# A change to a kernel

A Trainium2 kernel in raw Bass. Each change is traced through the code before it is run; then its result is given, and at the end why.

## The inputs

From the reference program:

~~~python
D_MODEL = 1024
BATCH = 1
SEQ = 512
DEPTH = 1
HEAD_DIM = 64
GRID_W = 64
NA_HEADS = 8
NA_KH = 8
NA_KW = 16
DIL_CONFIGS = ((128, 1), (512, 4), (2048, 16))
DIL_HEADS_PER_GROUP = 4
DIL_HEADS = DIL_HEADS_PER_GROUP * len(DIL_CONFIGS)
DIL_QBLOCK = 64
ROT_DIM = HEAD_DIM // 4
ROPE_THETA = 500000.0
D_FF = -(-8 * D_MODEL // (3 * 256)) * 256
EPS = 1e-6
NEG_INF = -1e30
WA = NA_HEADS * HEAD_DIM
WB = DIL_HEADS * HEAD_DIM
WB_OUT = DIL_HEADS_PER_GROUP * HEAD_DIM
W_IN = 3 * WA + 3 * WB + 2 * D_MODEL
f32 = jnp.float32
DEPTH_2 = 2
CTX_LEN = 256
N_MIXERS = 2
NORM_EPS = 1e-6
ATTN_HEADS = 16
ATTN_KV_HEADS = 4
HEAD_DIM_2 = D_MODEL // ATTN_HEADS
ATTN_GROUP = ATTN_HEADS // ATTN_KV_HEADS
Q_WIDTH = ATTN_HEADS * HEAD_DIM_2
KV_WIDTH = ATTN_KV_HEADS * HEAD_DIM_2
QKV_WIDTH = Q_WIDTH + 2 * KV_WIDTH
AXIS_DIM = HEAD_DIM_2 // 2
ROPE_THETA_2 = 10000.0
Q_BLOCK = 128
HGRN_WIDTH = D_MODEL
HGRN_EXPAND = 128
HGRN_HEADS = HGRN_WIDTH // HGRN_EXPAND
HGRN_DK = HGRN_EXPAND
def setup_inputs(seed=0):
    out = dict(first_inputs(seed))
    for name, value in second_inputs(seed + 1).items():
        if name != "x":
            out[name + "_2"] = value
    return out
def setup_inputs(seed=0):
    import zlib
    import numpy as np
    out = dict(_drawn_inputs(seed))
    spreads = {}
    factors = {'b_ada': 3.108,
     'g_norm1': 8.0,
     'g_norm2': 3.509,
     'b_gate': 8.0,
     'g_qa': 8.0,
     'g_ka': 8.0,
     'g_qb': 8.0,
     'g_kb': 8.0,
     'rpb': 8.0,
     'ctx_2': 4.189,
     'norm_mix_w_2': 3.746,
     'norm_ffn_w_2': 2.685,
     'attn_q_norm_2': 8.0,
     'attn_k_norm_2': 8.0,
     'hgrn_out_norm_2': 24.217}
    for name, (base, spread) in spreads.items():
        noise = np.random.default_rng([zlib.crc32(name.encode()), seed]).standard_normal(out[name].shape)
        drawn = base * np.exp(spread * noise) if base else spread * noise
        out[name] = __import__('jax').numpy.asarray(drawn.astype(out[name].dtype))
    for name, factor in factors.items():
        out[name] = (out[name] * factor).astype(out[name].dtype)
    return out
~~~

## The kernel

This version passes the check below. Parts that the changes do not touch are left out, as marked.

~~~python
from collections import namedtuple
from contextlib import ExitStack
import numpy as np
import concourse.bass as bass
from concourse import mybir
F32 = mybir.dt.float32
F32R = mybir.dt.float32r
BF16 = mybir.dt.bfloat16
U8 = mybir.dt.uint8
ALU = mybir.AluOpType
ACT = mybir.ActivationFunctionType
AX = mybir.AxisListType
NT = 512
NC = 256
TT = NT + NC
# ... lines 16 to 20 left out
USZ = 1024
# ... lines 22 to 25 left out
    ident = np.eye(128, dtype=np.float32)
# ... lines 27 to 59 left out
    mdl = np.zeros((128, 4, 768), np.float32)
# ... lines 61 to 67 left out
    masks = (mdl.reshape(128, 3072).view(np.uint32) >> 16).astype(np.uint16)
    masks = np.ascontiguousarray(masks).view(np.float32)
# ... lines 70 to 73 left out
        lo = (i // b) % 2 == 0
# ... lines 75 to 101 left out
    def __init__(self, ap, free=()):
        self.ap, self.rdy, self.free, self.busy = ap, [], list(free), False
class Ring:
    def __init__(self, aps, free=()):
        self.cells = [Cell(a, free) for a in aps]
        self.n = 0
    def peek(self):
        return self.cells[self.n % len(self.cells)]
    def next(self):
        c = self.cells[self.n % len(self.cells)]
        self.n += 1
        return c
# ... lines 114 to 117 left out
        self.T, self.cell, self.f, self.tok, self.late, self.apart = T, W["r"].next(), W["f"], [], [], []
        self.split, self.bank = 6, None
class Part:
    def __init__(self, c0, T, x, x_rdy, h):
        self.c0, self.T, self.x, self.x_rdy, self.h = c0, T, x, [list(t) for t in x_rdy], h
# ... lines 123 to 125 left out
        self.hi, self.lo, self.rdy, self.free = hi, lo, [], list(free)
Dma = namedtuple("Dma", "queue dst src waits name")
# ... lines 128 to 137 left out
Coef = namedtuple("Coef", "out scale gain t_mod")
Chunk = namedtuple("Chunk", "out terms first last waits t_done")
VCopy = namedtuple("VCopy", "on dst src t_mm t_free t_done")
# ... lines 141 to 151 stand in the diff
GSum = namedtuple("GSum", "s1 s2 hi lo t_in t_add t_free t_hi t_lo")
Resid = namedtuple("Resid", "x src gate n t_mm t_gate t_x t_done")
SiluF = namedtuple("SiluF", "src out t_mm t_free t_done")
# ... lines 155 to 181 left out
        self.eng, self.sems, self.seen = eng, sems, {}
    def wait_ge(self, *toks):
        most = {}
        for name, v in flat(toks):
            most[name] = max(most.get(name, 0), v)
        for name, v in most.items():
            if v > self.seen.get(name, 0):
                self.seen[name] = v
                self.eng.wait_ge(self.sems[name], v)
def build_program(nc, t_in, out):
    plan = []
    count, last = {}, {}
    def put(step):
        plan.append(type(step)(*map(frozen, step)))
    def tick(name, n=1):
        count[name] = count.get(name, 0) + n
        last[name[0]] = (name, count[name])
        return (name, count[name])
# ... lines 200 to 202 left out
    def dma(queue, dst, src, *waits, name=None):
        if name is None:
            name = f"d{len(dma_names)}"
        if name not in dma_names:
# ... lines 207 to 213 stand in the diff
        at = base[0]
        base[0] += (n * size + 31) // 32 * 32
        return place(name, [128, n], dt, at), at
    XL, _ = fixed("XL", 8 * NT)
    XC, XC_at = fixed("XC", 8 * NC)
    HLh, _ = fixed("HLh", 8 * NT, F32R)
    HLl, _ = fixed("HLl", 8 * NT, F32R)
# ... lines 221 to 226 left out
    CONST, _ = fixed("CONST", 640)
    COL, _ = fixed("COL", NCOLS)
    MOD1, _ = fixed("MOD1", 48)
    MOD2, _ = fixed("MOD2", 96)
    MOD3, _ = fixed("MOD3", 96)
    COEF, _ = fixed("COEF", 48)
    SMALL, _ = fixed("SMALL", 16)
    ROPE, _ = fixed("ROPE", 1024)
    LBS, _ = fixed("LBS", 40)
    AR = base[0]
    END = 229344
    ident, ones, bones, perm1, perm2 = (CONST[:, 128 * k:128 * k + 128] for k in range(5))
# ... lines 239 to 245 stand in the diff
    def give(b, *tok):
        b.free = list(flat(tok))
# ... lines 248 to 263 left out
    def getunit(src, rows, cols):
        u = Unit()
        u.key = (src, rows, cols)
        u.nk, u.n = len(rows), sum(n for _, n in cols)
        u.k, u.first_at, u.rel, u.rel_at = len(units), len(plan), None, None
        locate(u)
        shape = lambda t: t[:, 0:u.sz].rearrange("p (k n) -> p k n", k=u.nk)
        u.buf = RAW[u.k % NRAW][:, 0:u.sz]
        u.w, u.hi, u.lo = shape(RAW[u.k % NRAW]), shape(SHI[u.k % NSPL]), shape(SLO[u.k % NSPL])
        u.raw, u.on = f"d_raw{u.k % NRAW}", low_on[0]
        low_n[u.on] += 1
        u.tok = (u.on + "_lo", low_n[u.on])
# ... lines 276 to 284 left out
        u.key, u.nk, u.n = (src, m), 1, USZ
        locate(u)
        u.buf, u.raw = cell.ap, cell.raw
        u.t_free, u.at = list(cell.free), cell.at
# ... lines 289 to 293 left out
    def with_splits(steps):
        at, p = [], 0
# ... lines 296 to 307 left out
        at.sort(key=lambda q: q[0])
        done, n = [], 0
        for i, st in enumerate(steps):
# ... lines 311 to 321 left out
    work = [0.0]
    def arena(specs, free, end=END):
        at, rings = AR, {}
        for name, (n, cols, dt, size) in specs.items():
# ... lines 326 to 361 left out
        for _ in gen:
            pass
    def main_with(bg, main, every):
        for i, _ in enumerate(main, 1):
# ... lines 366 to 378 left out
        for _ in range(n):
# ... lines 380 to 407 left out
        cell.free, cell.at = [t], len(plan)
# ... lines 409 to 414 left out
    def mod(layer, part, k, ctxv=0):
# ... lines 416 to 424 left out
    def coef(layer, part, g, ctxv=0):
        c0 = 8 * (coef_n[0] % 6)
# ... lines 427 to 434 left out
        toks = []
# ... lines 436 to 456 left out
        s.free = [t_add]
        sq.tok = [t_add]
# ... lines 459 to 462 left out
        t_mm, t_ln, t_rs = tick("p_stat"), tick("a_ln"), tick("a_rs")
        out = a if sq.bank is None else b.ap
        put(Rstd(out, [(a, sq.tok)] + [(s.ap[:, 0:sq.T], t) for s, t in sq.apart], b.ap[:, 0:sq.T], b.free, t_mm, t_ln, t_rs))
        for s, _ in sq.apart:
# ... lines 467 to 475 left out
        r.free = [t1]
# ... lines 477 to 480 left out
        s.free = [t2, t3]
        h_rdy[k] = [t2, t3]
    def proj(u, c0, parts):
        toks = []
        for o, h, rdy, t_free in parts:
# ... lines 486 to 496 left out
    def accum(us_of, hid, parts, stats=()):
# ... lines 498 to 552 left out
    def headnorm(sq, bank, src, t_mm, T, gain, W, dst, t_dfree, views=None):
# ... lines 554 to 561 left out
        s.free = [t2]
        give(b2, t3)
        r.free = [t5]
        give(bank, t5)
        return t5
    def roped(n, t_n, T, perm, W, dst, t_dfree, t_rope, dview=None, xview=None):
# ... lines 568 to 574 left out
        n.free = [t9]
        r2.free = [t9]
        return t9
    flipv = [0]
    def vproj(src, c0, ntok, lhs, dst, dtok, dfree):
        ua = [getunit(src, ktiles(4 * a, 4), seg(c0, 256)) for a in range(2)]
        for i in range(ntok):
# ... lines 582 to 597 left out
            on = "a" if flipv[0] else "v"
# ... lines 599 to 602 left out
            yield
    flip = [0]
# ... lines 605 to 651 stand in the diff
                    toks[h].append(t2)
# ... lines 653 to 686 stand in the diff
        n = len(pairs)
        for i in range(n + 4):
            turn, read = 0 <= i - 2 < n, 0 <= i - 3 < n
            if turn:
                shares(pairs[i - 2])
            turns = s2(pairs[i - 2]) if turn else iter(())
            for _ in turns:
# ... lines 694 to 700 stand in the diff
                finish(pairs[i - 3][0], *done)
                if "done" in pairs[i - 3][1]:
                    emitted.add(pairs[i - 3][1]["done"])
# ... lines 704 to 710 left out
    def out_split(o, t_o, src, hi, lo, t_free):
        t1, t2 = tick("a_ohi"), tick("g_olo")
        put(OutSplit(src, hi, lo, t_o, t_free, t1, t2))
        o.free = [t1, t2]
        return [t1, t2]
    def gates(layer, part, ctxv=0):
# ... lines 717 to 725 left out
    def projected(src, cols, srcs):
        if (src, cols) in ready:
# ... lines 728 to 732 left out
        toks = yield from proj(u, 0, [(b.ap[:, 0:T], hh, rdy, b.free) for b, (c0, T, hh, rdy) in zip(bs, srcs)])
# ... lines 734 to 756 left out
    def normed_part(part, st, cf, t_cf, shift, W, hfree, scaled=None):
        W = {"f": scaled or W["f"]}
        rs = rstd(st)
        yield
        late = None
# ... lines 762 to 768 left out
    def turnover(us, wide, hid, accs, others, norm_of, keys, wait):
        side, starts, now = [], [], 0
        st = accs[-1][2]
        st.late, st.split = [st.f.cells.pop() for _ in range(3)], 5
# ... lines 773 to 789 left out
        for n, (part, gate, st) in enumerate(accs):
# ... lines 791 to 796 left out
        parts = others + [p for p, _, _ in accs]
        tiles = []
        for src, cols, ctx in keys:
            u = getunit(src, ktiles(0, 8), cols)
            tiles.append((u, take(), take() if ctx else None))
        done = {}
        for part in parts:
# ... lines 804 to 825 left out
        for (src, cols, ctx), (u, bl, bc) in zip(keys, tiles):
# ... lines 827 to 830 left out
    def joined(lats, ctx=None):
# ... lines 832 to 844 left out
    c_at = END - 3 * 4 * USZ
# ... lines 846 to 863 left out
    t_eps, t_g8 = tick("v_eps", 2), tick("v_g8", 3)
    put(Setup(d_col))
# ... lines 866 to 874 stand in the diff
    obs = [[place(f"ob{n}{j}", [128, NT], F32R, XC_at + (4096, 0)[j] + 2048 * i)[:, :] for i, n in enumerate("hl")]
           for j in range(2)]
    oa = [(oah[:, NT * k:NT * k + NT], oal[:, NT * k:NT * k + NT]) for k in range(4)]
    ob = [tuple(o) for o in obs]
    oa_rdy, ob_rdy = [[] for _ in range(4)], [[] for _ in range(2)]
    MK = W["mk"].cells[0].ap
# ... lines 881 to 883 left out
    for i, c in enumerate(ada_cells + early):
        c.at = 6.5 + 0.01 * i
# ... lines 886 to 892 stand in the diff
    put(Table("natural_log_exp_and_others"))
    first_splits.append(len(plan))
# ... lines 895 to 898 left out
    def v_tiles(k):
        if k % 2 == 0:
            v_tiles.unit = getunit("w_in", ktiles(k, 2), seg(1024, 512))
        u, toks = v_tiles.unit, []
# ... lines 903 to 911 left out
    def started():
        o = COEF[:, 0:8]
        late = None
        def pair(k):
# ... lines 916 to 919 left out
        for k in range(8):
# ... lines 921 to 934 left out
            toks = v_tiles(k)
# ... lines 936 to 938 left out
    toks = started()
    t_first = mod_tok[(0, 15)]
    scores.cells[1].free = st.bank.free
    for c in (W["va"].cells + W["qa"].cells + W["vb"].cells + W["qb"].cells + W["e"].cells):
        c.free = [t_first]
    MK = W["mk"].cells[0].ap.bitcast(BF16)
    d_mask, d_rope = [], []
    for i, (b, t) in enumerate(zip(v_banks, toks)):
        on = "av"[i % 2]
# ... lines 948 to 954 left out
    scores.cells[0].free = [t_first, t_c1]
# ... lines 956 to 958 left out
    va = W["va"].cells[0].ap.rearrange("p (t n) -> p t n", t=4)
    va_tok = []
# ... lines 961 to 995 left out
    mdl = MK.rearrange("p (r n) -> p r n", r=4)
    windows = ((128, 256, 0), (0, 384, 256), (0, 256, 640))
    biases = {}
    def bias_load(n, t_free):
        if n < 24:
            c = W["bi"].next()
            k, h, wide = n % 6 // 2, 2 * (n // 6) + n % 2, windows[n % 6 // 2]
# ... lines 1003 to 1005 left out
    def bias_done(n, tok):
        W["bi"].cells[n % 5].free = [tok]
        bias_load(n + 5, tok)
    for n in range(5):
# ... lines 1010 to 1040 stand in the diff
    vb_tok = []
    v4 = [nc.dram_tensor(f"v4_{g}", [NT, 256], F32, kind="Internal").ap() for g in range(3)]
    v4_tok = {}
    def dl_values(g):
        toks = []
# ... lines 1046 to 1077 left out
                c.free = [c2.free for c2 in W["e"].cells]
        return e2.next()
    def dl_items(j):
# ... lines 1081 to 1087 stand in the diff
                    for g in range(3):
                        q, k = qb_cells[("q", g, j)], qb_cells[("k", g, j)]
                        o = (slice(0, 512), slice(512, 640), slice(640, 768))[g]
# ... lines 1091 to 1109 stand in the diff
            qb_cells[(w_, g, 0)] = W["qb"].cells[2 * g + (w_ == "k")]
    gated = {}
    def gate_proj(m, off, W):
# ... lines 1113 to 1144 left out
    dense += [dl_qk(0, g, w) for g in range(2) for w in "qk"]
    dense += [dl_values(2), dl_qk(0, 2, "q"), dl_turned(2), dl_qk(0, 2, "k")]
    dense += [after("na 3 done"), qb2_cells()]
# ... lines 1148 to 1154 stand in the diff
    def ctx_part(gate):
        return (NT, NC, gate, xc, xc_rdy)
    def merge(W, hid):
        for p in range(4):
            hs = [hid[(2 * p + q) % len(hid)] for q in range(2)]
# ... lines 1160 to 1202 left out
    def ffn(W, hid, li, srcs, accs):
        done = 0
        groups = [list(range(4 * g, min(4 * g + 4, FT))) for g in range(6)]
        pend = []
        def out_of(g):
            tiles = groups[g]
            def us(c0):
                wide = USZ // len(tiles)
# ... lines 1211 to 1244 left out
    blk = all_now()
    W = arena({"hh": (6, 512, F32R, 4), "hl": (6, 512, F32R, 4), "f": (4, 512, F32, 4), "r": (2, 512, F32, 4)}, blk, c_at)
# ... lines 1247 to 1249 left out
    cdump.free = blk
# ... lines 1251 to 1266 left out
        c.free = all_now()
    ctx = Part(NT, NC, xc, xc_rdy, hc)
    def ctx_norm(free):
        one, two = (c.ap for c in W["r"].cells)
        own = {"r": Ring([one[:, 0:256]], free), "f": Ring([two[:, 0:256], two[:, 256:512]], free)}
        st = Stats(NC, own)
# ... lines 1273 to 1279 left out
        for i, _ in enumerate(main):
# ... lines 1281 to 1286 left out
        c.free = all_now()
# ... lines 1288 to 1294 left out
             lambda p, st, f: normed_part(p, st, cf, t_cf, lambda k: (mod(1, 0, k, 0), mtok(1, k)), H2, hfree, f),
             [("qkv", c, True) for c in (*kcols, qcols(0))], 5)
# ... lines 1297 to 1304 stand in the diff
        if ("qkv", cols) in ready:
            (b1, b2), (t1, t2) = ready.pop(("qkv", cols))
# ... lines 1307 to 1338 left out
    v2 = W["v"].cells[0].ap.rearrange("p (t n) -> p t n", t=6)
    v2_tok = []
    kcells = W["k"].cells
    qcell = {}
    def qtile(i):
        qcell[i] = W["q"].next()
# ... lines 1345 to 1374 stand in the diff
    vals = vproj("qkv", 1280, 6, lhs_cat, lambda i: v2[:, i, :], v2_tok, blk)
    def some_of(gen, n):
        for _ in range(n):
# ... lines 1378 to 1400 left out
    def with_ctx(us, layer, part, norm_part, gain, at, keys, wait):
        H2, lats = halves(W), lat_halves()
        ctx = Part(NT, NC, xc, xc_rdy, hc)
# ... lines 1404 to 1411 left out
    W = arena({"hh": (6, TT, F32R, 4), "hl": (6, TT, F32R, 4), "f": (4, TT, F32, 4), "r": (2, 512, F32, 4)}, all_now(), c_at)
    hid = hids(W)
    def with_mask(main):
        for i, _ in enumerate(main):
# ... lines 1416 to 1424 left out
    blk = all_now()
    W = arena({"v": (1, 6 * 256, F32, 4), "xy": (4, 2 * TT, F32, 4), "kk": (2, TT, F32, 4), "q": (2, NT, F32, 4),
               "sg": (2, NT, F32, 4), "t": (2, TT + 1, F32, 4), "ek": (1, TT + 1, F32, 4), "eq": (1, NT, F32, 4),
               "R": (1, 2 * NT, F32, 4), "A": (1, NT, F32, 4), "kt": (1, TT + 1, F32, 4), "S": (4, 128, F32, 4),
               "f": (1, NT, F32, 4), "r": (1, NT, F32, 4), "hh": (2, NT, F32R, 4), "hl": (2, NT, F32R, 4),
               "pe": (4, 8, F32, 4), "de": (4, 8, F32, 4)}, blk)
# ... lines 1431 to 1434 left out
    HM = HMASK.rearrange("p (l n) -> p l n", l=7)
    t_zero = tick("v_zero")
    put(Zero(W["kt"].cells[0].ap[:, 0:1], blk, t_zero))
    H = {}
# ... lines 1439 to 1443 left out
        bs, toks = yield from projected("hin", seg(2048 + 1024 * d + 128 * h, 128), cat)
# ... lines 1445 to 1449 left out
        for b, t, (c0, T, _, _) in zip(bs, toks, cat):
# ... lines 1451 to 1479 left out
        bs, toks = yield from projected("hin", seg(128 * h, 128), cat[:1])
# ... lines 1481 to 1484 left out
        q.rdy = [t]
# ... lines 1486 to 1491 left out
        bs, toks = yield from projected("hin", seg(1024 + 128 * h, 128), cat[:1])
# ... lines 1493 to 1498 left out
        s.rdy = [t_s]
# ... lines 1500 to 1577 left out
    def hlevels(h, At, a_tok):
        q = H[("q", h)]
        cells = [H[(h, d)][0] for d in range(2)]
        done = {}
        def left(lv):
            b = 1 << lv
            n = NT // (2 * b)
            R = W["R"].next()
# ... lines 1586 to 1624 left out
    def hhead(h):
# ... lines 1626 to 1634 left out
        R = W["R"].next()
        t = tick("g_diag")
        put(DiagK(R.ap[:, 0:NT], kf.ap[:, 0:NT], kb.ap[:, 0:NT], [kf.rdy, kb.rdy], R.free, t))
        kf.free = [kf.rdy, t]
        kb.free = [kb.rdy, t]
# ... lines 1640 to 1649 left out
        R.free = [t1]
# ... lines 1651 to 1711 left out
    def hwo(h0, stats=()):
# ... lines 1713 to 1724 left out
        c.rdy = []
# ... lines 1726 to 1748 left out
    W = arena({"hh": (6, NT, F32R, 4), "hl": (6, NT, F32R, 4), "f": (4, NT, F32, 4), "r": (2, 512, F32, 4)}, all_now())
# ... lines 1750 to 1764 left out
    with ExitStack() as ctx:
        S = {}
        for n in [*count, "a_hi", "g_lo", "v_lo", *(f"d_raw{i}" for i in range(NRAW))]:
            S[n] = ctx.enter_context(nc.semaphore("s_" + n))
        block = ctx.enter_context(nc.Block())
# ... lines 1770 to 1784 left out
        def _(eng):
# ... lines 1786 to 1795 left out
            def split(st):
# ... lines 1797 to 1802 left out
            def rstd_(st):
# ... lines 1804 to 1806 left out
                eng.activation(st.acc, st.acc, ACT.Exp, scale=-0.5).then_inc(S["a_rs"], 1)
            def norm_a(st):
                a.wait_ge(st.t_done, st.t_bias, st.t_hfree)
                eng.activation(st.hi, st.out, ACT.Identity, bias=st.bias).then_inc(S["a_nhi"], 1)
            def vcopy(st):
                if st.on == "a":
                    a.wait_ge(st.t_mm, st.t_free)
                    eng.activation(st.dst, st.src, ACT.Copy).then_inc(S["a_vcopy"], 1)
# ... lines 1815 to 1817 left out
            def hnorm(st):
                a.wait_ge(st.t_mm, st.t_rfree, t_eps)
                eng.activation(st.r, st.bank, ACT.Ln, scale=1.0 / 64, bias=eps).then_inc(S["a_hln"], 1)
# ... lines 1821 to 1831 stand in the diff
                    eng.activation(st.p, st.bank[:, 0:128 * len(st.blocks)], ACT.Copy).then_inc(S["a_flip"], 1)
            def share(st):
                a.wait_ge(st.t_rec, st.t_dfree, d_const)
# ... lines 1835 to 1841 stand in the diff
            def gate(st):
                a.wait_ge(st.t_mm, st.t_free)
                eng.activation(st.out, st.src, ACT.Sigmoid, bias=st.bias).then_inc(S["a_gate"], 1)
            def gsum(st):
                a.wait_ge(st.t_add, st.t_free)
                eng.activation(st.hi, st.s1, ACT.Copy).then_inc(S["a_ghi"], 1)
# ... lines 1848 to 1850 left out
            def up(st):
                a.wait_ge(st.t_mul, st.t_free)
                eng.activation(st.hi, st.f, ACT.Copy).then_inc(S["a_uhi"], 1)
            def lowerb(st):
                a.wait_ge(("v_lb", 3))
                eng.activation(LB[:, 1:3, :], LB[:, 1:3, :], ACT.Exp).then_inc(S["a_lb"], 1)
# ... lines 1857 to 1877 left out
            def scan_k(st):
                a.wait_ge(st.t_in, st.t_free)
                if st.back == 0:
                    for i in st.tiles:
                        at = slice(128 * i, 128 * i + 128)
                        eng.activation(st.ek[:, at], st.y[:, at], ACT.Exp, scale=-1.0,
                                       bias=st.pend[:, i:i + 1]).then_inc(S["a_eke"], 1)
                else:
                    eng.activation(st.ek[:, 128:TT], st.y[:, 128:TT], ACT.Exp).then_inc(S["a_eke"], 1)
            def scan_q(st):
# ... lines 1888 to 1890 left out
                else:
                    for i in range(4):
                        at = slice(128 * i, 128 * i + 128)
                        eng.activation(st.eq[:, at], st.x[:, at], ACT.Exp, scale=-1.0,
                                       bias=st.pend[:, i:i + 1]).then_inc(S["a_eqe"], 1)
# ... lines 1896 to 1974 left out
        def _(eng):
# ... lines 1976 to 2003 left out
            def coef_(st):
                v.wait_ge(st.t_mod)
                eng.scalar_tensor_tensor(out=st.out, in0=st.scale, scalar=1.0, in1=st.gain, op0=ALU.add,
                                         op1=ALU.mult).then_inc(S["v_coef"], 1)
            def vcopy(st):
                if st.on == "v":
                    v.wait_ge(st.t_mm, st.t_free)
                    eng.tensor_copy(st.dst, st.src).then_inc(S["v_vcopy"], 1)
            def hnorm(st):
# ... lines 2013 to 2017 left out
                eng.scalar_tensor_tensor(out=d, in0=s, scalar=st.gain, in1=r, op0=ALU.mult,
                                         op1=ALU.mult).then_inc(S["v_head"], 1)
            def hrope(st):
# ... lines 2021 to 2035 stand in the diff
                    eng.tensor_copy(st.p, st.bank[:, 0:128 * len(st.blocks)]).then_inc(S["v_flip"], 1)
            def share(st):
                v.wait_ge(st.t_exp)
# ... lines 2039 to 2045 stand in the diff
            def gsum(st):
                v.wait_ge(st.t_in)
                eng.tensor_tensor(st.s1, st.s1, st.s2, ALU.add).then_inc(S["v_gsum"], 1)
                v.wait_ge(st.t_hi, st.t_add, st.t_free)
                eng.tensor_tensor(st.lo, st.s1, st.hi.bitcast(F32), ALU.subtract).then_inc(S["v_glo"], 1)
            def resid(st):
                v.wait_ge(st.t_mm, st.t_gate, st.t_x)
                eng.scalar_tensor_tensor(out=st.x, in0=st.src, scalar=st.gate, in1=st.x, op0=ALU.mult,
                                         op1=ALU.add).then_inc(S["v_res"], 1)
            def up(st):
                v.wait_ge(st.t_mm, st.t_silu)
                eng.tensor_tensor(st.f, st.f, st.src, ALU.mult).then_inc(S["v_up"], 1)
                v.wait_ge(st.t_hi, st.t_mul, st.t_free)
                eng.tensor_tensor(st.lo, st.f, st.hi.bitcast(F32), ALU.subtract).then_inc(S["v_ulo"], 1)
# ... lines 2060 to 2143 left out
        def _(eng):
# ... lines 2145 to 2161 left out
            def hnorm(st):
                p.wait_ge(st.t_sq, st.t_bank, d_const)
                eng.matmul(st.bank, bones, st.sq, start=True, stop=True).then_inc(S["p_head"], 1)
            def hrope(st):
                p.wait_ge(st.t_x, st.t_bank)
# ... lines 2167 to 2179 stand in the diff
                    i = eng.transpose(st.bank[:, 128 * j:128 * j + 128], e, ident)
# ... lines 2181 to 2192 stand in the diff
                for i in range(4):
                    s = slice(128 * i, 128 * i + 128)
                    x = eng.matmul(st.bank[:, s], st.r[:, s], st.q[:, s], start=True, stop=True)
                x.then_inc(S["p_diag"], 1)
            def scan_t(st):
                p.wait_ge(st.t_in, st.t_bank)
# ... lines 2199 to 2204 left out
            def scan_s(st):
                p.wait_ge(st.t_in, st.t_bank)
# ... lines 2207 to 2230 left out
def small_columns(x):
# ... lines 2232 to 2234 left out
    parts = {
# ... lines 2236 to 2244 left out
def bias_windows(rpb):
# ... lines 2246 to 2250 left out
    parts = []
# ... lines 2252 to 2272 left out
        _, rows, cols = u.key
# ... lines 2274 to 2288 left out
def arrays_of(inputs, units):
# ... lines 2290 to 2298 left out
    arrays["k_w"][:w.size] = w
    return {"in_" + k: np.ascontiguousarray(v) for k, v in arrays.items()}
# ... lines 2301 to 2307 stand in the diff
    return np.ascontiguousarray(y.T).reshape(1, 512, 1024)
~~~

## The check

Each version is built for the chip and then run in the instruction-level simulator with its race detector on. The run must end, and the outputs must be finite and agree with the reference within bounds. A version can fail by a data race, a semaphore race, a deadlock, NaN or inf, wrong values, a read of memory that it has not written, or a refusal by the build. The simulator fills memory that was never written with NaN and refuses most reads of bytes that still belong to an earlier tile.

## Change 1, to the kernel above

~~~diff
--- before.py
+++ after.py
@@ -141,11 +141,12 @@
 HSq = namedtuple("HSq", "src out t_mm t_free t_done")
 HNorm = namedtuple("HNorm", "sq bank n r src dst dview rview gain t_sq t_bank t_mm t_rfree t_ln t_rs t_dfree t_done")
 HRope = namedtuple("HRope", "perm x bank r2 sin cos dst dview xview t_x t_bank t_mm t_r2free t_rope t_sin t_cos t_dfree t_done")
-Score = namedtuple("Score", "mms ps e m mask t_q t_ps t_mm t_efree t_mfree t_mask t_max t_exp")
+Score = namedtuple("Score", "tiles t_q t_ps t_mm t_efree t_max t_exp")
+ScoreTile = namedtuple("ScoreTile", "mms ps e m mask t_mask t_mfree")
 Flip = namedtuple("Flip", "blocks bank p on t_exp t_bank t_mm t_pfree t_done")
 Share = namedtuple("Share", "m dg t_exp t_rec t_dfree t_done")
-Pv = namedtuple("Pv", "p nk bank values dg t_p t_v t_dg t_bank t_mm")
-OutNorm = namedtuple("OutNorm", "bank o t_mm t_free t_rb t_done")
+Pv = namedtuple("Pv", "tiles p bank values dg t_p t_v t_dg t_bank t_mm")
+OutNorm = namedtuple("OutNorm", "bank o n t_mm t_free t_rb t_done")
 OutSplit = namedtuple("OutSplit", "src hi lo t_in t_free t_hi t_lo")
 Gate = namedtuple("Gate", "src out bias t_mm t_free t_done")
 GMul = namedtuple("GMul", "sg src t_mm t_sg t_done")
@@ -207,7 +208,7 @@
             dma_names.append(name)
         put(Dma(queue, dst, src, list(waits), name))
         return tick(name, 16)
-    base = [16512]
+    base = [4224]
     def place(name, shape, dt, at):
         return nc.alloc_sbuf_tensor_at(name, shape, dt, offset=at)
     def fixed(name, n, dt=F32, size=4):
@@ -239,7 +240,7 @@
     MODS = (MOD1, MOD2, MOD3)
     PS = nc.alloc_psum_tensor("PS", [128, 8 * 512], F32)
     banks = [Cell(PS[:, 512 * i:512 * i + 512]) for i in range(8)]
-    scores = Ring([PS[:, 0:768], PS[:, 1024:1792]])
+    scores = Ring([PS[:, 0:1024], PS[:, 1024:2048]])
     free_banks = [4, 5, 6, 7]
     def take():
         return banks[free_banks.pop(0)]
@@ -605,47 +606,50 @@
     def attention(items, W, finish):
         st, exps, dgs = {}, {}, {}
         def s1(pair):
-            mms, t_q, used = [], [], []
+            sizes, t_q, used, tiles = pair[0]["sizes"], [], [], []
+            n = len(sizes)
             for it in pair:
-                mm, t = it["scores"]()
-                work[0] += 2 * sum(at.stop - at.start for at, _, _ in mm)
-                mms.append(mm)
+                mms, t = it["scores"]()
+                work[0] += 2 * sum(sizes)
                 t_q += t
-                used.append((it["e"](), W["m"].next(), scores.next()))
-            n = pair[0]["n"]
-            masks, t_mask = zip(*(it.get("mask", (None, None)) for it in pair))
-            t_mm, t_max, t_exp = tick("p_score", 2), tick("v_max", 2), tick("a_exp", 2)
-            put(Score(mms, [ps.ap[:, 0:n] for _, _, ps in used], [e.ap[:, 0:n] for e, _, _ in used],
-                      [m.ap for _, m, _ in used], masks, t_q, [ps.free for _, _, ps in used], t_mm,
-                      [e.free for e, _, _ in used], [m.free for _, m, _ in used], t_mask, t_max, t_exp))
-            for h, (it, (e, m, ps)) in enumerate(zip(pair, used)):
-                one = lambda t: (t[0], t[1] - 1 + h)
-                ps.free = [one(t_max) if masks[h] else one(t_exp)]
-                if "masked" in it:
-                    it["masked"](one(t_max))
-                st[id(it)] = (e, one(t_exp))
-                exps[id(it)] = (m, one(t_exp))
+                used.append((mms, it["e"](), scores.next()))
+            t_mm, t_max, t_exp = tick("p_score", 2 * n), tick("v_max", 2 * n), tick("a_exp", 2 * n)
+            one = lambda t, i, h: (t[0], t[1] - 2 * n + 1 + 2 * i + h)
+            t_efree = [e.free for _, e, _ in used]
+            t_ps = [ps.free for _, _, ps in used]
+            for it, (_, e, ps) in zip(pair, used):
+                st[id(it)], exps[id(it)] = (e, []), []
+            for i, size in enumerate(sizes):
+                at = sum(sizes[0:i])
+                for h, (it, (mms, e, ps)) in enumerate(zip(pair, used)):
+                    m, (mask, t_mask) = W["m"].next(), it["mask"](i)
+                    c0 = it["at"][i]
+                    tiles.append(ScoreTile(mms[i], ps.ap[:, c0:c0 + size], e.ap[:, at:at + size], m.ap, mask, t_mask, m.free))
+                    ps.free = [one(t_exp if mask is None else t_max, i, h)]
+                    st[id(it)][1].append(one(t_exp, i, h))
+                    exps[id(it)].append((m, one(t_exp, i, h)))
+                    it["masked"](i, one(t_max, i, h))
+            put(Score(tiles, t_q, t_ps, t_mm, t_efree, t_max, t_exp))
+            for it in pair:
                 it["scored_by"](t_mm)
         def s2(pair):
             es, t_es = zip(*(st[id(it)] for it in pair))
-            nk = pair[0]["n"] // 128
-            wide = W["pt"].peek().ap.shape[1] >= 2 * pair[0]["n"]
-            cells = [W["pt"].next()] * 2 if wide else [W["pt"].next(), W["pt"].next()]
-            at = (0, nk) if wide else (0, 0)
+            sizes = pair[0]["sizes"]
+            nk = sum(sizes) // 128
+            tile_of = [i for i, size in enumerate(sizes) for _ in range(size // 128)]
+            p = W["pt"].next()
             blocks = [(h, j) for h in range(2) for j in range(nk)]
-            step = 4 if wide else 3
             toks = [[], []]
-            for n0 in range(0, 2 * nk, step):
-                part = blocks[n0:n0 + step]
+            for n0 in range(0, 2 * nk, 4):
+                part = blocks[n0:n0 + 4]
                 hs = sorted({h for h, _ in part})
                 b = take()
                 flip[0] ^= 1
                 on = "a" if flip[0] else "v"
                 work[0] += 256 * len(part)
                 t_mm, t2 = tick("p_flip"), tick(on + "_flip")
-                p, (h0, j0) = cells[hs[0]], part[0]
-                dst = p.ap[:, 128 * (at[h0] + j0):128 * (at[h0] + j0 + len(part))]
-                put(Flip([es[h].ap[:, 128 * j:128 * j + 128] for h, j in part], b.ap, dst, on, [t_es[h] for h in hs],
+                dst = p.ap[:, 128 * n0:128 * (n0 + len(part))]
+                put(Flip([es[h].ap[:, 128 * j:128 * j + 128] for h, j in part], b.ap, dst, on, [t_es[h][tile_of[j]] for h, j in part],
                          b.free, t_mm, p.free, t2))
                 give(b, t2)
                 for h in hs:
@@ -653,34 +657,34 @@
                     es[h].free = [t_mm]
                 yield
             for h, it in enumerate(pair):
-                st[id(it)] = (cells[h], at[h], toks[h])
+                st[id(it)] = (p, h * nk, toks[h])
         def shares(pair):
             d, toks = W["dg"].next(), []
             for h, it in enumerate(pair):
-                m, t_exp = exps.pop(id(it))
-                t_rec, t = tick("v_rec"), tick("a_share")
-                put(Share(m.ap, d.ap[:, 64 * h:64 * h + 64], t_exp, t_rec, d.free, t))
-                m.free = [t]
-                toks.append(t)
+                for i, (m, t_exp) in enumerate(exps.pop(id(it))):
+                    t_rec, t = tick("v_rec"), tick("a_share")
+                    put(Share(m.ap, d.ap[:, 128 * i + 64 * h:128 * i + 64 * h + 64], t_exp, t_rec, d.free, t))
+                    m.free = [t]
+                    toks.append(t)
             d.rdy = toks
             dgs[id(pair[0])] = d
         def s3(pair):
             ps, at, toks = zip(*(st.pop(id(it)) for it in pair))
             d = dgs.pop(id(pair[0]))
-            nk = pair[0]["n"] // 128
-            b = take()
-            vals = [[it["values"](j) for j in range(nk)] for it in pair]
-            work[0] += 512 * nk + 256
+            counts = [size // 128 for size in pair[0]["sizes"]]
+            nk, b = sum(counts), take()
+            vals = [[it["values"](i, j) for i, c in enumerate(counts) for j in range(c)] for it in pair]
+            work[0] += 512 * nk + 256 * len(counts)
             t_mm = tick("p_pv")
-            put(Pv([p.ap[:, 128 * a:128 * (a + nk)] for p, a in zip(ps, at)], nk, b.ap, [[v for v, _ in vs] for vs in vals], d.ap, list(toks),
+            put(Pv(counts, [p.ap[:, 128 * a:128 * (a + nk)] for p, a in zip(ps, at)], b.ap, [[v for v, _ in vs] for vs in vals], d.ap, list(toks),
                    vals[0][0][1], d.rdy, b.free, t_mm))
             for c in (*ps, d):
                 c.free = [t_mm]
             return b, t_mm
-        def normed(b, t_mm):
+        def normed(n, b, t_mm):
             o = W["o"].next()
             t_rb, t = tick("a_rb"), tick("v_onorm")
-            put(OutNorm(b.ap, o.ap, t_mm, o.free, t_rb, t))
+            put(OutNorm(b.ap, o.ap[:, 0:n], n, t_mm, o.free, t_rb, t))
             give(b, t)
             return o, t
         pairs = [items[i:i + 2] for i in range(0, len(items), 2)]
@@ -694,7 +698,7 @@
                 yield
                 break
             if read:
-                done = normed(*s3(pairs[i - 3]))
+                done = normed(128 * len(pairs[i - 3][0]["sizes"]), *s3(pairs[i - 3]))
                 yield
             yield from turns
             if read:
@@ -866,9 +870,9 @@
     LB = LBS[:, :].rearrange("p (a k) -> p a k", a=5)
     l0, l1 = (COL[:, COLS[n][0]:COLS[n][0] + 8] for n in ("lb0", "lb1"))
     W = arena({"va": (1, 4 * 512, F32, 4), "qa": (4, 512, F32, 4), "vb": (1, 3 * 4 * 256, F32, 4),
-               "qb": (6, 512, F32, 4), "mk": (1, 1536, F32, 4), "bi": (5, 384, F32, 4), "e": (4, 384, F32, 4),
-               "f": (4, 512, F32, 4), "pt": (3, 768, F32, 4), "r": (2, 512, F32, 4), "o": (2, 128, F32, 4), "dg": (2, 128, F32, 4),
-               "m": (8, 8, F32, 4)}, [])
+               "qb": (6, 512, F32, 4), "mk": (1, 1536, F32, 4), "bi": (5, 384, F32, 4), "e": (4, 640, F32, 4),
+               "f": (4, 512, F32, 4), "pt": (2, 1536, F32, 4), "r": (2, 512, F32, 4), "o": (2, 256, F32, 4), "dg": (2, 256, F32, 4),
+               "m": (16, 8, F32, 4)}, [])
     qb2 = [place(f"qb2_{i}", [128, 512], F32, AR + 2048 * i)[:, :] for i in range(6)]
     oah = place("oah", [128, 4 * NT], F32R, HCh_at)
     oal = place("oal", [128, 4 * NT], F32R, HCl_at)
@@ -886,7 +890,7 @@
     loads = {m: ada_load(0, m, c) for m, c in zip(first, [None] * 2 + early)}
     st = Stats(NT, W)
     st.bank = Cell(PS[:, 1024:1536])
-    st.late, st.split = [*W["pt"].cells, *W["f"].cells], 1
+    st.late, st.split = [W["e"].cells[0], *W["pt"].cells, *W["f"].cells], 1
     first_splits = []
     for k in range(8):
         square(st, k, xl[k], xl_rdy[k])
@@ -1010,31 +1014,34 @@
         bias_load(n, t_first)
     def na_items(j):
         res = []
-        for t in range(4):
+        for two in range(2):
+            keys = ((0, 256), (0, 384)) if two == 0 else ((128, 384), (256, 256))
             for h in range(2):
-                k0, k1 = max(0, t - 1), min(3, t + 1)
-                n = 128 * (k1 - k0 + 1)
-                it = {"n": n, "t": t, "j": j, "h": h}
-                block = 6 * j + 2 * (0, 1, 1, 2)[t] + h
-                def scores(t=t, h=h, k0=k0, n=n, it=it, block=block):
+                it = {"sizes": [n for _, n in keys], "at": (0, 512), "two": two, "j": j}
+                block = lambda i, two=two, h=h: 6 * j + 2 * ((0, 1), (1, 2))[two][i] + h
+                def scores(two=two, h=h, keys=keys):
                     q, k = qa_cells[("q", j)], qa_cells[("k", j)]
-                    it["mask"] = biases[block]
                     p0 = 64 * h
-                    return [(slice(0, n), q.ap[p0:p0 + 64, 128 * t:128 * t + 128],
-                             k.ap[p0:p0 + 64, 128 * k0:128 * k0 + n])], [q.rdy, k.rdy]
-                def scored_by(tok, t=t, h=h):
-                    if t == 3 and h == 1:
+                    mms = []
+                    for i, (k0, n) in enumerate(keys):
+                        q0 = 128 * (2 * two + i)
+                        mms.append([(slice(0, n), q.ap[p0:p0 + 64, q0:q0 + 128], k.ap[p0:p0 + 64, k0:k0 + n])])
+                    return mms, [q.rdy, k.rdy]
+                def scored_by(tok, last=two == 1 and h == 1):
+                    if last:
                         qa_cells[("q", j)].free = [tok]
                         qa_cells[("k", j)].free = [tok]
+                def masked(i, tok, two=two, block=block):
+                    if (two, i) != (0, 1):
+                        bias_done(block(i), tok)
                 it["scores"], it["scored_by"], it["e"] = scores, scored_by, W["e"].next
-                if t != 1:
-                    it["masked"] = lambda tok, block=block: bias_done(block, tok)
-                it["values"] = lambda jj, k0=k0, h=h: (va[:, k0 + jj, 128 * j + 64 * h:128 * j + 64 * h + 64], va_tok)
+                it["mask"], it["masked"] = lambda i, block=block: biases[block(i)], masked
+                it["values"] = lambda i, jj, keys=keys, h=h: (va[:, keys[i][0] // 128 + jj, 128 * j + 64 * h:128 * j + 64 * h + 64], va_tok)
                 res.append(it)
         return res
     def na_make(it, o, t_o):
-        j, t = it["j"], it["t"]
-        v = lambda a: a.rearrange("p (r c) -> p c r", r=8)[:, 16 * t:16 * t + 16, :]
+        j, two = it["j"], it["two"]
+        v = lambda a: a.rearrange("p (r c) -> p c r", r=8)[:, 32 * two:32 * two + 32, :]
         src = o.ap.rearrange("p (c r) -> p c r", r=8)
         oa_rdy[j] += out_split(o, t_o, src, v(oa[j][0]), v(oa[j][1]), [])
     vb = W["vb"].cells[0].ap.rearrange("p (g t n) -> p g t n", g=3, t=4)
@@ -1081,7 +1088,7 @@
         res = []
         for r in range(4):
             for h in range(2):
-                it = {"n": 768, "r": r, "j": j, "h": h}
+                it = {"sizes": [768], "at": (0,), "r": r, "j": j}
                 def scores(r=r, h=h):
                     p0 = 64 * h
                     mms, toks = [], []
@@ -1091,19 +1098,19 @@
                         kk = k.ap[p0:p0 + 64, 0:512] if g == 0 else k.ap[p0:p0 + 64, 128 * r:128 * r + 128]
                         mms.append((o, q.ap[p0:p0 + 64, 128 * r:128 * r + 128], kk))
                         toks += [q.rdy, k.rdy]
-                    return mms, toks
-                def values(jj, r=r, h=h):
+                    return [mms], toks
+                def values(i, jj, r=r, h=h):
                     c = 128 * j + 64 * h
                     g, t = (0, jj) if jj < 4 else (jj - 3, r)
                     return vb[:, g, t, c:c + 64], vb_tok
                 it["scores"], it["values"], it["e"] = scores, values, dl_e
-                it["scored_by"] = lambda tok: None
-                it["mask"] = (mdl[:, r, :], d_mask)
+                it["scored_by"], it["masked"] = lambda tok: None, lambda i, tok: None
+                it["mask"] = lambda i, r=r: (mdl[:, r, :], d_mask)
                 res.append(it)
         return res
     def dl_make(it, o, t_o):
         j, r = it["j"], it["r"]
-        ob_rdy[j] += out_split(o, t_o, o.ap, ob[j][0][:, r:NT:4], ob[j][1][:, r:NT:4],
+        ob_rdy[j] += out_split(o, t_o, o.ap[:, 0:128], ob[j][0][:, r:NT:4], ob[j][1][:, r:NT:4],
                                [mtok(0, 47)] if j else [])
     for g in range(3):
         for w_ in ("q", "k"):
@@ -1148,7 +1155,7 @@
     dense += [dl_qk(1, g, w) for g in range(3) for w in "qk"]
     dense += [early_gate(0, 0), early_gate(0, 8), note("turned"), early_gate(1, 0), early_gate(1, 8)]
     dense += [some(bg, 32)]
-    first_out = lambda it, o, t: (na_make if "t" in it else dl_make)(it, o, t)
+    first_out = lambda it, o, t: (na_make if "two" in it else dl_make)(it, o, t)
     weave((attention(heads, W, first_out), 0.6), (bgz(pipelined(dense)), 1.0))
     def lat_part(gate):
         return (0, NT, gate, xl, xl_rdy)
@@ -1297,8 +1304,8 @@
     joined(lats, ctx)
     blk = all_now()
     W = arena({"f": (4, 512, F32, 4), "r": (2, 512, F32, 4), "hh": (2, TT, F32R, 4), "hl": (2, TT, F32R, 4),
-               "q": (2, TT, F32, 4), "k": (2, TT, F32, 4), "v": (1, 6 * 256, F32, 4), "e": (4, TT, F32, 4),
-               "pt": (2, 2 * TT, F32, 4), "o": (2, 128, F32, 4), "dg": (2, 128, F32, 4), "m": (8, 8, F32, 4)}, blk, c_at)
+               "q": (2, TT, F32, 4), "k": (2, TT, F32, 4), "v": (1, 6 * 256, F32, 4), "e": (4, 1024, F32, 4),
+               "pt": (2, 2048, F32, 4), "o": (2, 256, F32, 4), "dg": (2, 256, F32, 4), "m": (16, 8, F32, 4)}, blk, c_at)
     hid = hids(W)
     cat = [(0, NT, hl, hl_rdy), (NT, NC, hc, hc_rdy)]
     def qk2(cell, cols, g, name):
@@ -1345,30 +1352,35 @@
         return (yield from qk2(qcell[i], qcols(i), gaq8, f"q2 {i}"))
     def att_items(i, hslot):
         res = []
-        todo = [(*tile, h) for tile in (("l", 0), ("c", 0), ("l", 1), ("l", 2), ("c", 1), ("l", 3)) for h in range(2)]
-        for kind, t, h in todo:
-            c0 = 128 * t + (0 if kind == "l" else NT)
-            k0, n = (0, TT) if kind == "l" else (NT, NC)
-            it = {"n": n, "c0": c0, "h": h, "hs": hslot}
-            def scores(c0=c0, k0=k0, n=n, h=h):
-                q, k = qcell[i], kcells[i // 4]
-                p0 = 64 * h
-                mms = [(slice(a, min(a + 512, n)), q.ap[p0:p0 + 64, c0:c0 + 128],
-                        k.ap[p0:p0 + 64, k0 + a:k0 + min(a + 512, n)]) for a in range(0, n, 512)]
-                return mms, [q.rdy, k.rdy]
-            def scored_by(tok, last=(kind == "l" and t == 3 and h == 1)):
-                if last:
-                    qcell[i].free = [tok]
-            kv = 2 * (i // 4) + h
-            it["scores"], it["scored_by"], it["e"] = scores, scored_by, W["e"].next
-            it["values"] = lambda jj, kv=kv, t0=(0 if kind == "l" else 4): (v2[:, t0 + jj, 64 * kv:64 * kv + 64], v2_tok)
-            res.append(it)
+        for tiles in ((2, 4), (0,), (3, 5), (1,)):
+            for h in range(2):
+                it = {"sizes": [TT if t < 4 else NC for t in tiles], "at": (0, TT), "tiles": tiles, "hs": hslot}
+                def scores(tiles=tiles, h=h):
+                    q, k = qcell[i], kcells[i // 4]
+                    p0, mms = 64 * h, []
+                    for t in tiles:
+                        k0 = 0 if t < 4 else NT
+                        mms.append([(slice(a - k0, min(a + 512, TT) - k0), q.ap[p0:p0 + 64, 128 * t:128 * t + 128],
+                                     k.ap[p0:p0 + 64, a:min(a + 512, TT)]) for a in range(k0, TT, 512)])
+                    return mms, [q.rdy, k.rdy]
+                def scored_by(tok, last=tiles == (1,) and h == 1):
+                    if last:
+                        qcell[i].free = [tok]
+                kv = 2 * (i // 4) + h
+                it["scores"], it["scored_by"], it["e"] = scores, scored_by, W["e"].next
+                it["mask"], it["masked"] = lambda i: (None, None), lambda i, tok: None
+                it["values"] = lambda i, jj, kv=kv, tiles=tiles: (v2[:, jj + (0 if tiles[i] < 4 else 4), 64 * kv:64 * kv + 64], v2_tok)
+                res.append(it)
         return res
     def make2(it, o, t_o):
-        h, c0 = it["hs"], it["c0"]
-        if c0 == 0:
+        h, (t, *ctx) = it["hs"], it["tiles"]
+        if t == 2:
             h.rdy = []
-        h.rdy += out_split(o, t_o, o.ap, h.hi[:, c0:c0 + 128], h.lo[:, c0:c0 + 128], h.free)
+        if ctx:
+            v = lambda a: a.rearrange("p (a n) -> p a n", n=256)[:, 1:3, 128 * (t - 2):128 * (t - 1)]
+            h.rdy += out_split(o, t_o, o.ap.rearrange("p (a n) -> p a n", a=2), v(h.hi), v(h.lo), h.free)
+        else:
+            h.rdy += out_split(o, t_o, o.ap[:, 0:128], h.hi[:, 128 * t:128 * t + 128], h.lo[:, 128 * t:128 * t + 128], h.free)
     def out2(i, hs):
         return accum(lambda c0: ([getunit("awo", (qcols(i),), seg(c0, 512))], 512),
                      [hs], [lat_part(gates(1, 2, 0)), ctx_part(gates(1, 2, 1))])
@@ -1821,11 +1833,11 @@
                 a.wait_ge(st.t_ln)
                 eng.activation(st.r, st.r, ACT.Exp, scale=-0.5).then_inc(S["a_hrs"], 1)
             def score(st):
-                for h in range(2):
-                    a.wait_ge((st.t_max[0], st.t_max[1] - 1 + h), st.t_efree[h])
-                    src, sign = (st.e[h], -1.0) if st.mask[h] is not None else (st.ps[h], 1.0)
-                    eng.activation(st.e[h], src, ACT.Exp, scale=sign, bias=st.m[h][:, 1:2],
-                                   accum_out=st.m[h][:, 2:3]).then_inc(S["a_exp"], 1)
+                for i, x in enumerate(st.tiles):
+                    a.wait_ge((st.t_max[0], st.t_max[1] - len(st.tiles) + 1 + i), st.t_efree[i % 2])
+                    src, sign = (x.e, -1.0) if x.mask is not None else (x.ps, 1.0)
+                    eng.activation(x.e, src, ACT.Exp, scale=sign, bias=x.m[:, 1:2],
+                                   accum_out=x.m[:, 2:3]).then_inc(S["a_exp"], 1)
             def flip_(st):
                 if st.on == "a":
                     a.wait_ge(st.t_mm, st.t_pfree)
@@ -1835,7 +1847,7 @@
                 eng.activation(st.dg, ones[:, 0:64], ACT.Copy, scale=st.m[:, 3:4]).then_inc(S["a_share"], 1)
             def onorm(st):
                 a.wait_ge(st.t_mm, st.t_free)
-                eng.activation(st.o, st.bank[:, 128:256], ACT.Copy).then_inc(S["a_rb"], 1)
+                eng.activation(st.o, st.bank[:, st.n:2 * st.n], ACT.Copy).then_inc(S["a_rb"], 1)
             def osplit(st):
                 a.wait_ge(st.t_in, st.t_free)
                 eng.activation(st.hi, st.src, ACT.Copy).then_inc(S["a_ohi"], 1)
@@ -2021,15 +2033,15 @@
                 v.wait_ge(st.t_mm, st.t_r2free, st.t_rope)
                 eng.tensor_tensor(st.r2, st.bank, st.sin, ALU.mult).then_inc(S["v_sin"], 1)
             def score(st):
-                for h in range(2):
-                    v.wait_ge((st.t_mm[0], st.t_mm[1] - 1 + h), st.t_mfree[h])
-                    low = st.m[h][:, 1:2]
-                    if st.mask[h] is not None:
-                        v.wait_ge(st.t_mask[h], st.t_efree[h])
-                        eng.tensor_tensor_reduce(st.e[h], st.ps[h], st.mask[h], -1.0, 3e38, ALU.add, ALU.min,
+                for i, x in enumerate(st.tiles):
+                    v.wait_ge((st.t_mm[0], st.t_mm[1] - len(st.tiles) + 1 + i), x.t_mfree)
+                    low = x.m[:, 1:2]
+                    if x.mask is not None:
+                        v.wait_ge(x.t_mask, st.t_efree[i % 2])
+                        eng.tensor_tensor_reduce(x.e, x.ps, x.mask, -1.0, 3e38, ALU.add, ALU.min,
                                                  low).then_inc(S["v_max"], 1)
                     else:
-                        eng.tensor_reduce(low, st.ps[h], AX.X, ALU.max, negate=True).then_inc(S["v_max"], 1)
+                        eng.tensor_reduce(low, x.ps, AX.X, ALU.max, negate=True).then_inc(S["v_max"], 1)
             def flip_(st):
                 if st.on == "v":
                     v.wait_ge(st.t_mm, st.t_pfree)
@@ -2039,7 +2051,7 @@
                 eng.reciprocal(st.m[:, 3:4], st.m[:, 2:3]).then_inc(S["v_rec"], 1)
             def onorm(st):
                 v.wait_ge(st.t_mm, st.t_rb)
-                eng.tensor_tensor(st.o, st.bank[:, 0:128], st.o, ALU.mult).then_inc(S["v_onorm"], 1)
+                eng.tensor_tensor(st.o, st.bank[:, 0:st.n], st.o, ALU.mult).then_inc(S["v_onorm"], 1)
             def gmul(st):
                 v.wait_ge(st.t_mm, st.t_sg)
                 eng.tensor_tensor(st.sg, st.sg, st.src, ALU.mult).then_inc(S["v_gmul"], 1)
@@ -2167,13 +2179,14 @@
                 eng.matmul(st.bank, st.perm, st.x, start=True, stop=True).then_inc(S["p_perm"], 1)
             def score(st):
                 p.wait_ge(st.t_q, st.t_ps)
-                parts = len(st.mms[0])
-                for j in range(parts):
-                    for h in range(2):
-                        at, q, k = st.mms[h][j]
-                        i = eng.matmul(st.ps[h][:, at], q, k, start=True, stop=True)
-                        if j == parts - 1:
-                            i.then_inc(S["p_score"], 1)
+                for n in range(0, len(st.tiles), 2):
+                    parts = len(st.tiles[n].mms)
+                    for j in range(parts):
+                        for x in st.tiles[n:n + 2]:
+                            at, q, k = x.mms[j]
+                            i = eng.matmul(x.ps[:, at], q, k, start=True, stop=True)
+                            if j == parts - 1:
+                                i.then_inc(S["p_score"], 1)
             def flip_(st):
                 p.wait_ge(st.t_exp, st.t_bank)
                 for j, e in enumerate(st.blocks):
@@ -2181,12 +2194,18 @@
                 i.then_inc(S["p_flip"], 1)
             def pv(st):
                 p.wait_ge(st.t_dg, st.t_bank)
-                eng.transpose(st.bank[:, 128:256], st.dg, ident)
+                n = 128 * len(st.tiles)
+                for c in range(0, n, 128):
+                    eng.transpose(st.bank[:, n + c:n + c + 128], st.dg[:, c:c + 128], ident)
                 p.wait_ge(st.t_p, st.t_v)
-                for j in range(st.nk):
-                    for h in range(2):
-                        i = eng.matmul(st.bank[64 * h:64 * h + 64, 0:128], st.values[h][j], st.p[h][:, 128 * j:128 * j + 128],
-                                       start=j == 0, stop=j == st.nk - 1)
+                j = 0
+                for t, nk in enumerate(st.tiles):
+                    at = slice(128 * t, 128 * t + 128)
+                    for k in range(nk):
+                        for h in range(2):
+                            i = eng.matmul(st.bank[64 * h:64 * h + 64, at], st.values[h][j], st.p[h][:, 128 * j:128 * j + 128],
+                                           start=k == 0, stop=k == nk - 1)
+                        j += 1
                 i.then_inc(S["p_pv"], 1)
             def diag_q(st):
                 p.wait_ge(st.t_in, st.t_bank)
@@ -2301,7 +2320,7 @@
 def kernel(**inputs):
     import concourse.bacc as bacc
     from concourse.bass_utils import run_bass_kernel_spmd
-    nc = bacc.Bacc("TRN2", target_bir_lowering=False, num_devices=1)
+    nc = bacc.Bacc("TRN2", target_bir_lowering=False, num_devices=1, dynamic_dma_scratch_size=4096)
     units = build(nc)
     r = run_bass_kernel_spmd(nc, [arrays_of(inputs, units)], core_ids=[0])
     y = r.results[0]["out_0"]
~~~

### Trace

1. Hunks in order.
   - Tuples: `Score` gets a list of `ScoreTile`; `Pv` gets `tiles`; `OutNorm` gets `n`.
   - `base` goes from 16512 to 4224.
   - `scores` slots become `PS[:, 0:1024]` and `PS[:, 1024:2048]`, banks 0-1 and 2-3.
   - `s1`, `s2`, `shares`, `s3`, `normed`: several query tiles per item; semaphores `p_score`, `v_max`, `a_exp`; rings `e`, `m`, `pt`, `dg`, `o`.
   - First arena resized; `st.late` takes `W["e"].cells[0]` and two `pt` cells.
   - `na_items`, `na_make`, `dl_items`, `dl_make`, `first_out`: tile pairs and masks by index.
   - Second arena resized; `att_items` and `make2` take tiles (2,4), (0,), (3,5), (1,).
   - Engine code on ACT, DVE and PE loops over tiles. `kernel` sets `dynamic_dma_scratch_size=4096`.

2. Space. The first arena grows by 1024 words in `e`, 768 in `pt` (3072 against 2304), 256 in `o`, 256 in `dg` and 64 in `m`. That is 2368 words, or 9472 bytes. The second grows by 1024+1024+256+256+64 = 2624 words, or 10496 bytes. The base falls by 12288 bytes, so both still fit. 16512 is 16384+128 and 4224 is 4096+128, which agrees with the scratch argument. How many descriptors go through the Pool queue is left out.

3. Semaphore counts. With two tiles, n=2 and each tick adds 4. `one` gives total-4+1+2i+h, so tiles are numbered (0,h0), (0,h1), (1,h0), (1,h1). ACT and DVE wait for `t - len(st.tiles) + 1 + i`, the same values. PE walks `st.tiles[n:n + 2]` and increments on each last part in that order. For `dl` n=1 and the tick is 2. The counts agree.

4. Do rings wrap too early? `m` has 16 cells. A pair takes at most 4, and `shares(pairs[i - 2])` frees them two turns later, so a cell is reused well after its free token is set. `pt` gives one cell per pair: pair k's cell is reused by `s2` of k+2 in turn k+4, while `s3` of k is put in turn k+3. `dg` likewise has two cells with `s3` before reuse. Flip widths: `na` uses 2*640 = 1280 of 1536, `dl` 1536, `att` 2048. These close.

5. Bias order. `masked` now runs before `put(Score(...))`, so a bias DMA waiting on `v_max` precedes its producer in the plan. For j=0, two=0 the masks are blocks 0,1,2,3; only 0 and 1 are released, loading 5 and 6. For two=1 the masks are 2,3,4,5, and 5 was already queued. For j=1 blocks 6-9 are loaded on the release of 1-4. No score needs a load queued behind its own maximum, and a masked maximum needs no exp of the same score. There is no cycle.

6. `st.late` now holds `e.cells[0]`, whose `free` is later set to `[t_first]`. Could a square there be overwritten? The first writer for scores is DVE after `p_score`; the statistics matmul is earlier on PE, and the Trainium skill's TensorE page says matmuls complete in program order. Whether `ada_cells` overlay that cell is in lines left out, as is the form of `e2`; neither is charged.

7. PV and output. For n=256, `st.dg` halves are transposed into columns 256-511 and results go to 0-255: one bank in all. Heads lie at partitions 0-63 and 64-127, so their accumulation groups are in different quadrants, and tile 1 starts only after tile 0 is finished. ACT copies 256:512, then DVE multiplies after `t_rb`. `make2` with t=2 maps columns 256-383 and 512-639, which are tiles 2 and 4; t=3 gives 384-511 and 640-767. `na_make` covers 32 columns per pair of tiles. Indices are right.

8. PSUM banks of score tiles. For `na`, `"at": (0, 512)` puts tile 0 (256 or 384 columns) in the slot's first bank and tile 1 in its second. For `dl` there is one tile. For `att`, `"at": (0, TT)` gives tile 0 columns 0-767 and tile 1 columns 768-1023. The bank edge is 512, so tile 0's columns 512-767 and tile 1's columns 768-1023 share the slot's second bank, on all 128 partitions. No matmul crosses an edge: 0-511, 512-767, 768-1023.

9. Does something order PE's tile 1 after the readers of tile 0? PE waits once, `p.wait_ge(st.t_q, st.t_ps)`, and `t_ps` was captured before this score's tokens were set. In slot 0 it writes tile 0 h0, with h1 in slot 1, then goes straight to tile 1 h0 at columns 768-1023 of bank 1. DVE needs only the first `p_score` increment before `eng.tensor_reduce(low, x.ps, AX.X, ALU.max, negate=True)` over 0-767, which reads bank 1. No wait on `v_max` stands between the PE writes. The reduction covers 768 PSUM columns at one per cycle, while PE has only short matmuls left, so the two are open on one bank together. The old code never wrote the slot again before its `free` token.

10. A second pairing exists in the same place. ACT reads tile 0 h0 (`src` is `x.ps`, because the mask is None) after the first `v_max`. DVE proceeds through tile 0 h1 to tile 1 h0, columns 768-1023 of bank 1, and its wait names only `p_score` and `t_mfree`. Nothing keeps ACT's read of columns 512-767 apart from that read. The Trainium skill's PSUM page says any two engines on one bank and quadrant collide, at disjoint columns and read against read as well, with wrong data as the result. The byte ranges do not overlap, so a detector that goes by bytes alone would stay silent; one that checks banks would not.

11. Forecast. Counts, rings, space, indices and bias order close. The remaining fault is the second bank of each score slot in the second attention, for tiles (2,4) and (3,5), where PE writes while DVE or ACT reads without an ordering wait. It is expected on every schedule of that stage and would be reported as a PSUM bank conflict. The doubt is whether the check works by bank, plus the unseen overlays of `e`.

Verdict before the run: it fails with a data race (chance of passing: 45 in 100).

### Result

The version failed with a data race.

~~~text
PsumBankConflict: PSUM bank conflict (core 0): DVE READ(PS) and the earlier PE WRITE(PS) both use PSUM bank 1, partitions 0-31, and nothing orders them: the earlier instruction is PE instruction #4265 and engine DVE is only synchronized with PE instructions through #4263.
Prior Instruction I-17539 :  PE Matmult out=[dt.float32@PS_set+768:[[4096, 128], [1, 256]]] in=[dt.float32@k_94_188_set+512:[[768, 64], [1, 256]], dt.float32@q_92_186_set+512:[[768, 64], [1, 128]]] start_tensor_calc=True stop_tensor_calc=True tile_size=(64, 128) tile_position=(0, 0)  update:S[s_p_score]++1
Current Instruction I-8747 : DVE TensorReduce wait:S[s_p_score]>=49 out=[dt.float32@m_107_201_set+1:[[8, 128], [1, 1]]] in=[dt.float32@PS_set:[[4096, 128], [1, 768]]] op=AluOpType.max axis=AxisListType.X negate=True  update:S[s_v_max]++1
~~~

## Trying a fix

Steps 8 to 10 found it. PE #4265 writes `PS` 768-1023, context tile 4 head 0; DVE's `TensorReduce`, `s_p_score` >= 49, reads 0-767 of tile 2. Both use bank 1. PE must wait for the earlier tile's `a_exp`, which also orders step 10's reads.

~~~diff
--- before.py
+++ after.py
@@ -2183,5 +2183,7 @@
                     parts = len(st.tiles[n].mms)
                     for j in range(parts):
-                        for x in st.tiles[n:n + 2]:
+                        for t, x in enumerate(st.tiles[n:n + 2], n):
+                            if n and x.mask is None:
+                                p.wait_ge((st.t_exp[0], st.t_exp[1] - len(st.tiles) + t - 1))
                             at, q, k = x.mms[j]
                             i = eng.matmul(x.ps[:, at], q, k, start=True, stop=True)
~~~

For t = 2 and 3 the waits name exactly `a_exp` of tiles 0 and 1, the same heads. Each exp follows its maximum, so both readers finish before PE writes, and DVE's next read follows that write. Masked tiles keep separate banks and gain no wait. Those exps need only earlier matmuls, so no cycle is visible. The remaining risk is a left-out split placed awkwardly on ACT, or a later fault in the second attention that the first report hid. Chance of passing: 88 in 100.

The patched version passed the check.

The run confirms that no race remains in the simulator; the patched version was not run on a chip. The patch cures the fault: PE really waits for the exponential of the same head's earlier tile. It gives up PE's overlap of the second tile's matmuls with those readers, while the two tiles stay in one step. Holding DVE's maxima and ACT's exponentials until all of a head's matmuls and maxima are done is another place. That no left-out split disturbs the order on ACT was a guess; the run ended without a deadlock.

## Why change 1 failed

The deciding rule is from the Trainium skill's PSUM page: two different engines on one bank and quadrant at once collide even at disjoint columns, reads against reads included. Before the change a slot held one tile: DVE waited for that head's last part, ACT for its maximum, and PE for the slot's `free` token before it wrote there again. A chip would be harmed if the accesses overlap: error 1004 and wrong reads.

The trace in hindsight. The forecast was right. Steps 8 and 9 decided it. The result settles step 11's doubt whether the check works by bank: it does. Step 10's ACT and DVE pairing was not reported, since the run stopped earlier; the patched version orders it through PE's wait, because DVE's read of the second tile follows a matmul that follows ACT's exponential. Step 6 left the overlays of `e` open on left-out lines; the passing run reported nothing there.

To carry over. When several score tiles are packed into one PSUM slot, divide their column ranges by the 512-column bank, and check that accesses by two different engines to the same bank and 32-partition quadrant are ordered, even where their columns are disjoint.
